# A change to a kernel

A Trainium2 kernel in raw Bass. Each change is traced through the code before it is run; then its result is given, and at the end why.

## The inputs

From the reference program:

~~~python
D_MODEL = 1024
BATCH = 1
SEQ = 512
DEPTH = 2
GRID_W = 64
CTX_LEN = 256
N_MIXERS = 3
RW_HEAD = 64
RW_HEADS = D_MODEL // RW_HEAD
RW_DECAY_LORA = 64
RW_AAA_LORA = 64
RW_GATE_LORA = 128
AT_HEAD = 128
AT_Q_HEADS = D_MODEL // AT_HEAD
AT_KV_HEADS = 2
Q_BLOCK = 128
ROPE_BASE = 10000.0
NA_HEAD = 64
NA_HEADS = D_MODEL // NA_HEAD
WIN_H = 8
WIN_W = 16
D_FF = -(-8 * D_MODEL // (3 * 256)) * 256
N_RWKV = len(range(0, DEPTH, N_MIXERS))
N_GQA = len(range(1, DEPTH, N_MIXERS))
N_NA = len(range(2, DEPTH, N_MIXERS))
RMS_EPS = 1e-6
LNX_EPS = 64e-5
NORM_EPS = 1e-12
kernel_name = "hybrid_rwkv7_gqa_natten_prefix_dit"
~~~

The reference program's inputs, by name, type and shape:

~~~text
x: float32 [1, 512, 1024]
c: float32 [1, 1024]
ctx: float32 [1, 256, 1024]
c_ctx: float32 [1024]
mod_w: float32 [2, 1024, 6144]
mod_b: float32 [2, 6144]
norm_mix: float32 [2, 1024]
norm_ffn: float32 [2, 1024]
ff_w1: float32 [2, 1024, 2816]
ff_w3: float32 [2, 1024, 2816]
ff_w2: float32 [2, 2816, 1024]
rw_mu: float32 [1, 6, 1024]
rw_wr: float32 [1, 1024, 1024]
rw_wk: float32 [1, 1024, 1024]
rw_wv: float32 [1, 1024, 1024]
rw_wo: float32 [1, 1024, 1024]
rw_w0: float32 [1, 2, 1024]
rw_w1: float32 [1, 2, 1024, 64]
rw_w2: float32 [1, 2, 64, 1024]
rw_a0: float32 [1, 2, 1024]
rw_a1: float32 [1, 2, 1024, 64]
rw_a2: float32 [1, 2, 64, 1024]
rw_g1: float32 [1, 1024, 128]
rw_g2: float32 [1, 128, 1024]
rw_kk: float32 [1, 1024]
rw_ka: float32 [1, 1024]
rw_rk: float32 [1, 16, 64]
rw_lnx_g: float32 [1, 1024]
rw_lnx_b: float32 [1, 1024]
at_wq: float32 [1, 1024, 1024]
at_wk: float32 [1, 1024, 256]
at_wv: float32 [1, 1024, 256]
at_wo: float32 [1, 1024, 1024]
at_gq: float32 [1, 128]
at_gk: float32 [1, 128]
na_wqkv: float32 [0, 1024, 3072]
na_wo: float32 [0, 1024, 1024]
na_gq: float32 [0, 64]
na_gk: float32 [0, 64]
na_rpb: float32 [0, 16, 15, 31]
~~~

## The kernel

This version passes the check below. Parts that the changes do not touch are left out, as marked.

~~~python
from contextlib import ExitStack
import numpy as np
import concourse.bass as bass
from concourse import mybir
F32 = mybir.dt.float32
F32R = mybir.dt.float32r
ALU = mybir.AluOpType
ACT = mybir.ActivationFunctionType
AX = mybir.AxisListType.X
P = 128
D = 1024
CT = D // P
CTX, LAT = 256, 512
TOK = CTX + LAT
SEGS = ((0, CTX), (CTX, LAT))
# ... lines 16 to 34 left out
    def __init__(self, eng, sem):
        self.eng, self.sem, self.off, self.n, self.outer = eng, sem, 0, 0, []
# ... lines 37 to 47 left out
def signal(eng, ins, sem, value):
    ins.then_inc(sem, 1)
    eng.wait_ge(sem, value)
# ... lines 51 to 62 left out
    def __init__(self, nc, ctx):
        self.nc, self.ctx, self.count = nc, ctx, 0
    def sb(self, name, shape):
        return self.ctx.enter_context(self.nc.sbuf_tensor(name, shape, F32))
    def sem(self, name):
        return self.ctx.enter_context(self.nc.semaphore(name))
# ... lines 69 to 72 left out
    def __init__(self, c, ctx, d, name, deep):
        sb = lambda n, s: ctx.enter_context(c.nc.sbuf_tensor(f"{name}_{n}", s, F32))
        sem = lambda n: ctx.enter_context(c.nc.semaphore(f"{name}_{n}"))
        self.c, self.nc, self.deep = c, c.nc, deep
        self.raw = [sb(f"raw{s}", [P, 4, MOD_W]) for s in range(deep)]
        self.row = sb("row", [P, MOD_W])
        self.loaded = [sem(f"loaded{s}") for s in range(deep)]
        self.product, self.copied, self.turned, self.stored = (sem(n) for n in ("product", "row_copied", "turned", "stored"))
        self.src = d["mod_w"].rearrange("l (k p) e -> l p k e", p=P)
        self.first = 0
# ... lines 83 to 87 left out
        l, at = n // (MOD_BLOCKS // 2), n % (MOD_BLOCKS // 2) * MOD_W
# ... lines 89 to 109 left out
    def copy(self, act, n):
        m = n - self.first
        act.wait_ge(self.product, 2 * m + 2)
        need(act, self.turned, m)
        self.nc.scalar.copy(self.row[:], self.bank(m)[:, 0:MOD_W]).then_inc(self.copied, 1)
# ... lines 115 to 117 left out
        mod = c.mod[:].rearrange("p l m r -> p (l m) r")
# ... lines 119 to 125 left out
def opening(c, d, a, spilled):
    nc = c.nc
    T = TOK // P
    with ExitStack() as ctx:
        sb = lambda n, s: ctx.enter_context(nc.sbuf_tensor(n, s, F32))
        sem = lambda n: ctx.enter_context(nc.semaphore(n))
        rows = [sb(f"par_rows{n}", [P, P]) for n in range(3)]
        xt, xs, h = sb("xt", [P, T, D]), sb("x_scaled", [P, T, D]), sb("x_channels", [P, CT, TOK])
        squares, std = sb("x_squares", [P, T]), sb("x_std", [P, T])
# ... lines 135 to 139 left out
        squared, rooted, inverted, scaled = (sem(n) for n in ("x_squared", "x_rooted", "x_inverted", "x_was_scaled"))
# ... lines 141 to 161 left out
        with nc.Block() as block:
# ... lines 163 to 277 left out
            def _(act):
# ... lines 279 to 282 left out
                for t in range(T):
                    if t in (0, 2):
                        act.wait_ge(x_loaded[t // 2], 16)
                    nc.scalar.activation(xs[:, t, :], xt[:, t, :], ACT.Square, accum_out=squares[:, t:t + 1]).then_inc(squared, 1)
                act.wait_ge(squared, T)
                nc.scalar.activation(std[:], squares[:], ACT.Sqrt, scale=1.0 / D, bias=c.eps[:, 0:1]).then_inc(rooted, 1)
# ... lines 289 to 291 left out
                for k in range(CT):
                    act.wait_ge(s_turned, k + 1)
                    nc.scalar.activation(a[:, k, 1:CTX + 1], scaled_bank(k)[0][:, 0:CTX], ACT.Identity,
                                         scale=c.gain[:, 0, 0, 1, k:k + 1], bias=c.mod[:, 0, k, 1:2]).then_inc(a_ctx, 1)
# ... lines 296 to 361 stand in the diff
        self.nc = c.nc
        self.raw, self.hi, self.lo = sb("raw", F32), sb("hi", F32R), sb("lo", F32R)
        self.loaded, (self.rounded, self.rest, self.product) = c.weight_sems[0:2], c.weight_sems[2:5]
        self.at, self.loads = c.weight_units, c.weight_loads
        c.weight_units, c.weight_loads = c.weight_units + units, [c.weight_loads[s] + loads[s] for s in range(2)]
# ... lines 367 to 376 left out
    def subtract(self, eng, n, s, k_tiles):
        eng.wait_ge(self.rounded, self.at + n + 1)
# ... lines 379 to 381 left out
def three_passes(pe, out, w, x, first, last):
    pe.matmul(out, w[0], x[0], start=first, stop=False)
    pe.matmul(out, w[0], x[1], start=False, stop=False)
    return pe.matmul(out, w[1], x[0], start=False, stop=last)
def rwkv_inputs(c, d, a, xx, hidden, full, dram):
    nc = c.nc
    with ExitStack() as ctx:
        sb = lambda n, s, dt=F32: ctx.enter_context(nc.sbuf_tensor(n, s, dt))
        sem = lambda n: ctx.enter_context(nc.semaphore(n))
        w = SplitWeights(c, ctx, "proj", CT, 3 * (CT + 1), (15, 14))
        mods = Modulation(c, ctx, d, "mod1", 3)
        mods.first = MOD_EARLY
# ... lines 394 to 407 left out
        def mods_after(u):
            counts = [4 if n % (CT + 1) == CT else 1 for n in range(UNITS - 1)] + [0]
            first = MOD_EARLY + AHEAD + sum(counts[:u])
            return list(range(first, min(first + counts[u], MOD_BLOCKS)))
        class Unit:
            def __init__(self, first, i=0):
                if isinstance(i, int):
                    first, i = first + 2 * i, 0
                self.i, self.n, self.s = i, first + 2 * i, first % 2
                self.loads = first // 2 + i + (1 if first >= (CT, 2 * CT + 1)[self.s] else 0)
                self.first = first
# ... lines 419 to 534 left out
                    def shift(self, k):
                        v.tensor_tensor(xx[:, k, :], a[:, k, 0:PAD], a[:, k, 2:PAD + 2], ALU.add).then_inc(shifted, 1)
                        dve.wait_ge(shifted, 2 * k + 1)
                        v.scalar_tensor_tensor(xx[:, k, :], xx[:, k, :], 0.5, a[:, k, 1:PAD + 1], ALU.mult, ALU.subtract)\
                            .then_inc(shifted, 1)
                        dve.wait_ge(shifted, 2 * k + 2)
# ... lines 541 to 593 left out
            def _(pool):
                class Pool(Part):
                    eng = pool
                    def mix(self, q, k, s):
                        m = CT * q + k
                        pool.wait_ge(mix_rounded, m + 1)
                        signal(pool, nc.gpsimd.tensor_tensor(column(mix_lo[q % 2], k), full[s][:],
                                                             column(mix_hi[q % 2], k).bitcast(F32), ALU.subtract), mix_rest, m + 1)
                schedule(Pool())
# ... lines 603 to 606 left out
    def __init__(self, g):
        self.g, self.t, self.j = g, g // PER_PAIR, g % PER_PAIR
        self.third, self.parity, self.pair = g % 3, g % 2, self.t % 2
        self.lowest = (GROUP * self.j, (0, 8, 4)[self.j])
# ... lines 611 to 615 left out
    def __init__(self):
        self.total, self.number, self.key = {}, {}, {}
# ... lines 618 to 623 left out
def recurrence(c, d, dram, hidden, full):
    nc = c.nc
    with ExitStack() as ctx:
        sb = lambda n, s: ctx.enter_context(nc.sbuf_tensor(n, s, F32))
        sem = lambda n: ctx.enter_context(nc.semaphore(n))
# ... lines 629 to 642 left out
        ident, centre = sb("ident_heads", [P, CH]), sb("centre_heads", [P, CH])
# ... lines 644 to 656 left out
        tables, masks_loaded, stored = sem("head_tables"), sem("masks_loaded"), sem("pair_stored")
# ... lines 658 to 671 left out
        before = lambda e: ep[0][:, :, 0:CH] if e == 0 else ep[1][:, :, 1:]
# ... lines 673 to 971 left out
        with nc.Block() as block:
# ... lines 973 to 1201 left out
                    def spread(self, bank, norm):
                        for i in range(TOK // P):
                            for h in range(2):
                                mm = pe.matmul(tokens_of(bank)[half(h), i * P:(i + 1) * P],
                                               norm[:, 2 * i + h:2 * i + h + 1].to_broadcast([P, CH]), c.ident[:],
                                               start=True, stop=True)
                        return mm
# ... lines 1209 to 1356 left out
            def _(act):
                a = nc.scalar
                class Act(Part):
# ... lines 1360 to 1386 left out
                    def feature(self, t, name):
# ... lines 1388 to 1397 left out
                        elif name in ("sigmoid0", "sigmoid1", "sigmoid2", "sigmoid3"):
# ... lines 1399 to 1405 left out
                            ins = a.activation(dst[:], tokens_of(work(use, "side", t, name.replace("sigmoid", "map"))), ACT.Sigmoid,
                                               bias=col((PW0, PW0 + CT, PA0, PA0 + CT)[m], t))
# ... lines 1408 to 1428 left out
                        elif name == "y_root":
                            after(act, use, t, "y_sum")
                            ins = a.activation(norm_y[:], work(use, "side", t, "y_sum")[:, 0:2 * (TOK // P)], ACT.Sqrt,
                                               scale=1.0 / CH, bias=c.eps[:, 1:2])
# ... lines 1433 to 1436 left out
            def _(pool):
                g = nc.gpsimd
                class Pool(Part):
# ... lines 1440 to 1463 left out
                    def feature(self, t, name):
# ... lines 1465 to 1467 left out
                        if name in ("b_gate0", "b_gate1"):
                            e = int(name[6])
                            after(pool, use, t, f"key_gate{e}", "kk_scale")
                            ins = g.tensor_tensor(b_in[s][e][:], b_in[s][e][:], kk[:], ALU.mult)
                        elif name in ("k_gate0", "k_gate1"):
                            e = int(name[6])
                            after(pool, use, t, f"key_gate{e}")
                            ins = g.tensor_tensor(k_in[s][e][:], k_in[s][e][:], k_s[s][:], ALU.mult)
                        elif name == "k_sum":
                            after(pool, use, t, "k_gate0", "k_gate1", "kk_sum")
                            ins = g.tensor_tensor(tmp[:], k_in[s][0][:], k_in[s][1][:], ALU.add)
                        elif name in ("r_decay0", "r_decay1"):
# ... lines 1480 to 1484 left out
                            ins = g.tensor_tensor(ar[s][e][:, :, 1, :], chunks(r_s[s]), through(e), ALU.mult)
# ... lines 1486 to 1489 left out
                                ins = g.tensor_copy(ends[s][:, 1, :], ep[1][:, :, 0:1].rearrange("p n o -> p (n o)"))
                        ins.then_inc(features["pool"], 1)
# ... lines 1492 to 1498 stand in the diff
    with ExitStack() as ctx:
        w = SplitWeights(c, ctx, name, CT, CT, (CT // 2, CT // 2))
        added = ctx.enter_context(nc.semaphore(f"{name}_added"))
        if from_dram:
            x_hi, x_lo, h_loaded = (ctx.enter_context(nc.semaphore(f"{name}_{n}")) for n in (
                "rhs_rounded", "rhs_rest", "residual_loaded"))
            x_loaded = [ctx.enter_context(nc.semaphore(f"{name}_rhs_loaded{n}")) for n in range(2)]
            whole = ctx.enter_context(nc.sbuf_tensor(f"{name}_rhs", [P, CT, TOK], F32))
        view = weight.rearrange("(k p) e -> p k e", p=P)
        with nc.Block() as block:
            @block.sync
            def _(sp):
                def pair(i):
                    for s in range(2):
                        cols = slice(s * P, s * P + P) if isinstance(i, int) else bass.ds((2 * i + s) * P, P)
                        w.load(sp, 2 * i + s, s, view[:, :, cols])
                        if from_dram and isinstance(i, int):
                            part = slice(4 * s, 4 * s + 4)
                            sp.dma_start(whole[:, part, :], from_dram[0][:, part, :]).then_inc(x_loaded[s], 16)
                    if from_dram and isinstance(i, int):
                        sp.dma_start(h[:], from_dram[1]).then_inc(h_loaded, 16)
                by_two(sp, 0, CT // 2, pair)
            @block.tensor
            def _(pe):
                def pair(i):
                    for s in range(2):
                        n = 2 * i + s
                        pe.wait_ge(w.rest, w.at + n + 1)
# ... lines 1527 to 1534 left out
                        mm.then_inc(w.product, 1)
                by_two(pe, 0, CT // 2, pair)
            @block.scalar
            def _(act):
                def pair(i):
                    for s in range(2):
                        w.round(act, 2 * i + s, s, i, CT)
                        if from_dram and isinstance(i, int):
# ... lines 1543 to 1549 stand in the diff
                    dve.wait_ge(w.product, w.at + m + 1)
                    for q, (at, width) in enumerate(segs):
                        r = 1 if at == 0 else 0
# ... lines 1553 to 1568 left out
                    dve.wait_ge(h_loaded, 16)
                    by_two(dve, 1, CT // 2, pair)
                else:
# ... lines 1572 to 1578 stand in the diff
    HT = FT // 2
    UP, UNITS = 2 * HT, 2 * HT + CT
    at0 = segs[0][0]
    with ExitStack() as ctx:
# ... lines 1583 to 1589 stand in the diff
            "activated", "multiplied", "g_rounded", "g_rest", "added"))
        up = [d[n][layer].rearrange("(k p) e -> p k e", p=P) for n in ("ff_w1", "ff_w3")]
        down = d["ff_w2"][layer].rearrange("(k p) e -> p k e", p=P)
# ... lines 1593 to 1601 left out
        with nc.Block() as block:
            @block.sync
            def _(sp):
                def tile(half, m, parity):
                    col = (half * HT + m) * P
                    cols = slice(col, col + P) if isinstance(m, int) else bass.ds(col, P)
                    for s in range(2):
                        w.load(sp, UNITS * half + 2 * m + s, s, up[s][:, :, cols])
                def outputs(half, j):
                    for s in range(2):
                        col = (2 * j + s) * P
                        cols = slice(col, col + P) if isinstance(j, int) else bass.ds(col, P)
                        w.load(sp, UNITS * half + UP + 2 * j + s, s, down[:, half * HT:(half + 1) * HT, cols])
# ... lines 1615 to 1626 stand in the diff
                                                  (hi[:, k, at:at + width], lo[:, k, at:at + width]),
                                                  k == 0, k == CT - 1)
                        mm.then_inc(w.product, 1)
                def outputs(half, j):
                    for s in range(2):
                        pe.wait_ge(w.rest, w.at + UNITS * half + UP + 2 * j + s + 1)
                        if not isinstance(j, int):
                            pe.wait_ge(added, ns * (CT * half + 2 * j + s - 1))
                        for k in range(HT):
# ... lines 1636 to 1639 left out
                            for q, (at, width) in enumerate(segs):
                                g = slice(at - at0, at - at0 + width)
                                mm = three_passes(pe, c.bank[4 + 2 * s + q][:, 0:width],
                                                  (w.hi[s][:, k, :], w.lo[s][:, k, :]),
# ... lines 1644 to 1649 stand in the diff
                def finish(half, m, parity, s):
                    t = HT * half + m
                    if s == 0:
                        act.wait_ge(w.product, w.at + UNITS * half + 2 * m + 1)
# ... lines 1654 to 1661 left out
                               g_rounded, t + 1)
                def tile(half, m, parity):
                    for s in range(2):
# ... lines 1665 to 1679 stand in the diff
                    t = HT * half + m
                    dve.wait_ge(w.product, w.at + UNITS * half + 2 * m + 2)
                    dve.wait_ge(activated, t + 1)
                    for q, (at, width) in enumerate(segs):
                        g = slice(at - at0, at - at0 + width)
                        ins = nc.vector.tensor_tensor(prod[:, g], c.bank[4 * parity + 2 + q][:, 0:width], silu[:, g], ALU.mult)
# ... lines 1686 to 1691 left out
                def add(half, m, s):
                    dve.wait_ge(w.product, w.at + UNITS * half + UP + m + 1)
# ... lines 1694 to 1699 left out
                def tile(half, m, parity):
                    for s in range(2):
                        w.subtract(dve, UNITS * half + 2 * m + s, s, CT)
# ... lines 1703 to 1710 stand in the diff
                    for s in range(2):
                        w.subtract(dve, UNITS * half + UP + 2 * j + s, s, HT)
                        if not isinstance(j, int):
# ... lines 1714 to 1723 stand in the diff
    with ExitStack() as ctx:
# ... lines 1725 to 1738 stand in the diff
        wk = d["at_wk"][0].rearrange("(k p) e -> p k e", p=P)
        wq = d["at_wq"][0].rearrange("(k p) e -> p k e", p=P)
        def segs_of(n):
            return SEGS if isinstance(n, int) and n < KV_HEADS else SEGS[1:]
        def steps(eng, step, order=None):
# ... lines 1744 to 1753 left out
        with nc.Block() as block:
            @block.sync
            def _(sp):
                sp.dma_start(wv[:], d["at_wv"][0].rearrange("(k p) e -> p k e", p=P)).then_inc(v_loaded, 16)
                for s in range(2):
                    w.load(sp, s, s, wk[:, :, s * P:(s + 1) * P])
                for t, s in ((cos, "k_cos"), (sin, "k_sin"), (swap, "k_swap")):
                    sp.dma_start(t[:], d[s]).then_inc(tables, 16)
                with sp.Fori(0, HEADS // 2) as i:
                    for s in range(2):
                        w.load(sp, 2 * i + s + KV_HEADS, s, wq[:, :, bass.ds((2 * i + s) * P, P)])
# ... lines 1765 to 1782 stand in the diff
                        pe.wait_ge(w.rest, w.at + n + 1)
                        need(pe, copied, n - 1)
                        for kt in range(CT):
# ... lines 1786 to 1789 left out
                        mm.then_inc(w.product, 1)
                    if there(n - 1):
                        pe.wait_ge(squared, n)
# ... lines 1793 to 1796 left out
                        mm.then_inc(summed, 1)
                    if there(n - 2):
                        if isinstance(n, int) and n == KV_HEADS:
                            pe.wait_ge(tables, 48)
                        pe.wait_ge(normed, n - 1)
                        need(pe, rotated, n - 2)
                        for b in range(2):
                            mm = pe.matmul(c.bank[4][half(b), 0:LAT], swap[half(b), half(b)], raw[s][half(b), CTX:TOK],
                                           start=True, stop=True)
                        mm.then_inc(swapped, 1)
# ... lines 1807 to 1820 stand in the diff
                    if there(n - 1):
                        act.wait_ge(summed, n)
                        need(act, normed, n - 1)
                        for at, width in segs_of(n - 1):
                            ins = nc.scalar.activation(std[:, at:at + width], c.bank[5 + (at > 0)][:, 0:width], ACT.Sqrt,
                                                       scale=1.0 / P, bias=c.eps[:, 0:1])
                        ins.then_inc(rooted, 1)
                    if there(n):
                        act.wait_ge(w.product, w.at + n + 1)
# ... lines 1830 to 1833 left out
                        signal(act, ins, copied, n + 1)
                        at = segs_of(n)[0][0]
                        nc.scalar.activation(sq[s][:, at:], raw[s][:, at:], ACT.Square).then_inc(squared, 1)
# ... lines 1837 to 1844 stand in the diff
                        w.subtract(pool, n + 1, 1 - s, CT)
                steps(pool, step)
            @block.vector
            def _(dve):
                order = Order(dve, order_sem)
                v_ = nc.vector
                def step(n, s, i=None):
# ... lines 1852 to 1865 left out
                    if there(n - 1):
                        at = segs_of(n - 1)[0][0]
                        gain = PGK if at == 0 else PGQ
                        dve.wait_ge(rooted, n)
                        order(v_.reciprocal(std[:, at:], std[:, at:]))
# ... lines 1871 to 1877 stand in the diff
    QT = LAT // P
    T = TOK // P
# ... lines 1880 to 1883 left out
    with ExitStack() as ctx:
        sb = lambda n, s: ctx.enter_context(nc.sbuf_tensor(n, s, F32))
        sem = lambda n: ctx.enter_context(nc.semaphore(n))
# ... lines 1887 to 1889 left out
        scored, maxed, expd, scaled, turned, copied, out_ready, out_rounded, out_rest, order = (
# ... lines 1891 to 1896 left out
        with nc.Block() as block:
# ... lines 1898 to 1938 left out
            def _(act):
# ... lines 1940 to 1944 left out
                def copy(n):
                    h, at = n // QT, n % QT * P
                    act.wait_ge(turned, n + 1)
                    need(act, out_ready, h - 1)
                    signal(act, nc.scalar.copy(pt[h % 2][:, :, at:at + P].rearrange("p (b s) t -> p b s t", b=2),
                                               c.banks[:, 4:6, 0:HALF].rearrange("p b (s t) -> p b s t", t=P)), copied, n + 1)
# ... lines 1951 to 1964 left out
            def _(dve):
                step = Order(dve, order)
                v_ = nc.vector
# ... lines 1968 to 1972 left out
                def scale(n):
                    s = n % 3
                    dve.wait_ge(expd, n + 1)
                    step(v_.reciprocal(rec[:, s:s + 1], den[:, s:s + 1]))
                    signal(dve, v_.tensor_scalar(prob[s][:], prob[s][:], rec[:, s:s + 1], None, ALU.mult), scaled, n + 1)
                def rest(h):
# ... lines 1979 to 1990 left out
def store(c, h, out):
    nc = c.nc
    T = LAT // P
    with ExitStack() as ctx:
        y = ctx.enter_context(nc.sbuf_tensor("y_rows", [P, T, D], F32))
        turned, copied, stored = (ctx.enter_context(nc.semaphore(n)) for n in ("out_turned", "out_turned_copied", "stored"))
        rows = out[0].rearrange("(t p) e -> t p e", p=P)
        with nc.Block() as block:
            @block.tensor
            def _(pe):
                for t in range(T):
                    for q in range(2):
                        n = 2 * t + q
                        if n >= 4:
                            pe.wait_ge(copied, n - 3)
                        for k in range(4):
                            mm = pe.transpose(c.bank[n % 4][:, k * P:(k + 1) * P],
                                              h[:, 4 * q + k, CTX + t * P:CTX + (t + 1) * P], c.ident[:])
                        mm.then_inc(turned, 1)
            @block.vector
            def _(dve):
                for n in range(2 * T):
                    dve.wait_ge(turned, n + 1)
                    nc.vector.tensor_copy(y[:, n // 2, 512 * (n % 2):512 * (n % 2) + 512], c.bank[n % 4][:])\
                        .then_inc(copied, 1)
            @block.sync
            def _(sp):
                for t in range(T):
                    sp.wait_ge(copied, 2 * t + 2)
                    sp.dma_start(rows[t], y[:, t, :]).then_inc(stored, 16)
                sp.wait_ge(stored, 16 * T)
def backbone(nc, d, out):
    with ExitStack() as ctx:
        c = Core(nc, ctx)
        c.banks = ctx.enter_context(nc.psum_tensor("banks", [P, 8, 512], F32))
        c.bank = [c.banks[:, n, :] for n in range(8)]
        c.pair = [c.banks[:, n:n + 2, :].rearrange("p b s -> p (b s)") for n in (4, 6)]
        c.ident, c.ones_head, c.ones = c.sb("ident", [P, P]), c.sb("ones_head", [P, P]), c.sb("ones", [P, P])
        c.fold = c.sb("fold", [P, 2])
        c.par, c.mod, c.gain = c.sb("par", [P, NPAR]), c.sb("mod", [P, 2, 48, 2]), c.sb("gain", [P, 2, 2, 2, CT])
        c.cond, c.eps = c.sb("cond", [P, CT, 32]), c.sb("eps", [P, 2])
        rkv_dram = [nc.dram_tensor(n, [P, CT, TOK], F32, kind="Internal").ap() for n in ("r_all", "k_all", "v_all", "mixed_all")]
# ... lines 2033 to 2041 stand in the diff
        with nc.sbuf_tensor("hidden", [P, 3, TOK], F32) as hidden, nc.sbuf_tensor("mix_full0", [P, PAD], F32) as full0, \
                nc.sbuf_tensor("mix_full1", [P, PAD], F32) as full1:
            full = (full0, full1)
            with nc.sbuf_tensor("shifted", [P, CT, PAD], F32) as xx, nc.sbuf_tensor("normed", [P, CT, PAD + 2], F32) as a:
                opening(c, d, a, spill)
# ... lines 2047 to 2061 stand in the diff
        "rw_ka", "rw_rk", "rw_lnx_g", "rw_lnx_b", "at_wq", "at_wk", "at_wv", "at_wo", "at_gq", "at_gk"]
def shape_tables():
    f = np.float32
# ... lines 2065 to 2103 left out
~~~

## The check

Each version is built for the chip and then run in the instruction-level simulator with its race detector on. The run must end, and the outputs must be finite and agree with the reference within bounds. A version can fail by a data race, a semaphore race, a deadlock, NaN or inf, wrong values, a read of memory that it has not written, or a refusal by the build. The simulator fills memory that was never written with NaN and refuses most reads of bytes that still belong to an earlier tile.

## Change 1, to the kernel above

~~~diff
--- before.py
+++ after.py
@@ -296,66 +296,89 @@
                 for n in (8, 9):
                     mods.copy(act, n)
 class Norm:
-    def __init__(self, c, ctx, name, h, layer, kind, hi, lo, segs):
-        sb = lambda n, s: ctx.enter_context(c.nc.sbuf_tensor(f"{name}_{n}", s, F32))
-        self.c, self.h, self.layer, self.kind, self.hi, self.lo, self.segs = c, h, layer, kind, hi, lo, segs
-        self.std, self.scaled = sb("std", [P, TOK]), sb("scaled", [P, 2, TOK])
-        self.full = sb("full", [P, 2, TOK])
-        (self.squared, self.summed, self.rooted, self.inverted, self.normed, self.written, self.rounded,
-         self.rest) = c.norm_sems
-        self.tiles, self.before = CT * c.norms, c.norm_segs
-        c.norms, c.norm_segs = c.norms + 1, c.norm_segs + len(segs)
-        self.number = c.norms
+    SUMS, LATENT, CONTEXT = 6, 4, 5
+    def __init__(self, c, h, layer, kind, hi, lo, segs):
+        self.c, self.nc, self.h, self.layer, self.kind, self.hi, self.lo, self.segs = c, c.nc, h, layer, kind, hi, lo, segs
         self.at0 = segs[0][0]
-        self.banks = {CTX: c.bank[6], 0: c.bank[7]}
+        self.blocks = range(self.at0 // P, TOK // P)
+        self.x, self.pool_sum, self.rows = c.norm_x, c.norm_acc, c.norm_rows
+        (self.squared, self.pooled, self.summed, self.rooted, self.inverted, self.spread_done, self.normed, self.rounded,
+         self.rest_lat, self.rest_ctx) = c.norm_sems
+        self.number, self.steps, self.ctx_tiles = c.norms, c.norm_steps, c.norm_ctx
+        self.tiles = CT * self.number
+        c.norms, c.norm_steps = c.norms + 1, c.norm_steps + CT * len(segs)
+        c.norm_ctx += CT if len(segs) > 1 else 0
+    def clear(self, pool):
+        self.nc.gpsimd.memset(self.pool_sum[:], 0.0).then_inc(self.pooled, 1)
+    def square(self, act, m, s):
+        act.wait_ge(self.pooled, 7 * self.number + 1 + m)
+        act.activation(self.x[:, s:s + 1, self.at0:], self.h[:, bass.ds(m, 1), self.at0:], ACT.Square).then_inc(self.squared, 1)
+    def accumulate(self, pool, m, s):
+        pool.wait_ge(self.squared, self.tiles + 1 + m)
+        pool.wait_ge(self.pooled, 7 * self.number + 1 + m)
+        pool.tensor_tensor(self.pool_sum[:, self.at0:], self.pool_sum[:, self.at0:], self.x[:, s, self.at0:], ALU.add)\
+            .then_inc(self.pooled, 1)
+    def table(self, act):
+        act.activation(self.rows[:, CT - 1:CT], self.c.eps[:, 0:1], ACT.Sqrt)
+    def last_squares(self, act):
+        for b in range(2):
+            act.activation(self.x[:, b, self.at0:], self.h[:, CT - 2 + b, self.at0:], ACT.Square).then_inc(self.squared, 1)
+    def sums(self, pe):
+        c, bank = self.c, self.c.bank[self.SUMS]
+        pe.wait_ge(self.pooled, 7 * (self.number + 1))
+        for n, i in enumerate(self.blocks):
+            pe.matmul(bank[:, n:n + 1], self.pool_sum[:, i * P:(i + 1) * P], c.ones[:, 0:1], start=True, stop=False,
+                      skip_group_check=True)
+        for b in range(2):
+            pe.wait_ge(self.squared, self.tiles + CT - 1 + b)
+            for n, i in enumerate(self.blocks):
+                mm = pe.matmul(bank[:, n:n + 1], self.x[:, b, i * P:(i + 1) * P], c.ones[:, 0:1], start=False, stop=(b == 1),
+                               skip_group_check=True)
+        mm.then_inc(self.summed, 1)
+    def root(self, act):
+        n = len(self.blocks)
+        act.wait_ge(self.summed, self.number + 1)
+        act.activation(self.rows[:, 0:n], self.c.bank[self.SUMS][:, 0:n], ACT.Sqrt, scale=1.0 / D, bias=self.c.eps[:, 0:1])\
+            .then_inc(self.rooted, 1)
+    def invert(self, dve):
+        n = len(self.blocks)
+        dve.wait_ge(self.rooted, self.number + 1)
+        dve.reciprocal(self.rows[:, 0:n], self.rows[:, 0:n]).then_inc(self.inverted, 1)
+    def spread(self, pe):
+        pe.wait_ge(self.inverted, self.number + 1)
+        for n, i in enumerate(self.blocks):
+            out = self.spread_of(0 if i < CTX // P else CTX)
+            at = i * P if i < CTX // P else i * P - CTX
+            mm = pe.matmul(out[:, at:at + P], self.rows[:, n:n + 1].to_broadcast([P, P]), self.c.ident[:], start=True, stop=True)
+        mm.then_inc(self.spread_done, 1)
+    def spread_of(self, at):
+        return self.c.bank[self.CONTEXT if at == 0 else self.LATENT]
+    def scale(self, dve, k):
+        dve.wait_ge(self.spread_done, self.number + 1)
+        if k >= 3:
+            dve.wait_ge(self.rest_lat, self.tiles + k - 2)
+        for at, n in self.segs:
+            r = 1 if at == 0 else 0
+            dve.scalar_tensor_tensor(self.x[:, k % 3, at:at + n], self.h[:, k, at:at + n],
+                                     self.c.gain[:, self.layer, self.kind, r, k:k + 1], self.spread_of(at)[:, 0:n],
+                                     ALU.mult, ALU.mult).then_inc(self.normed, 1)
+    def shift(self, k, at):
+        return self.c.mod[:, self.layer, 24 * self.kind + k, (1 if at == 0 else 0):(2 if at == 0 else 1)]
+    def high(self, act, k):
+        for q, (at, n) in enumerate(self.segs):
+            act.wait_ge(self.normed, self.steps + len(self.segs) * k + q + 1)
+            act.activation(self.hi[:, k, at:at + n], self.x[:, k % 3, at:at + n], ACT.Identity, bias=self.shift(k, at))\
+                .then_inc(self.rounded, 1)
+    def low(self, eng, k, at):
+        q, n = (len(self.segs) - 1, LAT) if at else (0, CTX)
+        eng.wait_ge(self.rounded, self.steps + len(self.segs) * k + q + 1)
+        eng.scalar_tensor_tensor(self.lo[:, k, at:at + n], self.x[:, k % 3, at:at + n], self.shift(k, at),
+                                 self.hi[:, k, at:at + n].bitcast(F32), ALU.add, ALU.subtract)\
+            .then_inc(self.rest_lat if at else self.rest_ctx, 1)
     def ready(self, pe, k):
-        pe.wait_ge(self.rest, self.tiles + k + 1)
-    def sums(self, pe):
-        for k in range(CT):
-            pe.wait_ge(self.squared, self.tiles + k + 1)
-            for at, n in self.segs:
-                mm = pe.matmul(self.banks[at][:, 0:n], self.c.ones[:], self.full[:, k % 2, at:at + n],
-                               start=(k == 0), stop=(k == CT - 1))
-            mm.then_inc(self.summed, 1)
-    def squares(self, act):
-        for k in range(CT):
-            if k >= 2:
-                act.wait_ge(self.summed, self.tiles + k - 1)
-            signal(act, act.activation(self.full[:, k % 2, self.at0:], self.h[:, k, self.at0:], ACT.Square),
-                   self.squared, self.tiles + k + 1)
-    def write(self, act):
-        c, ns, at0 = self.c, len(self.segs), self.at0
-        act.wait_ge(self.summed, self.tiles + CT)
-        for at, n in self.segs:
-            act.activation(self.std[:, at:at + n], self.banks[at][:, 0:n], ACT.Sqrt, scale=1.0 / D,
-                           bias=c.eps[:, 0:1]).then_inc(self.rooted, 1)
-        for k in range(CT):
-            act.wait_ge(self.normed, self.tiles + k + 1)
-            if k >= 2:
-                act.wait_ge(self.rest, self.tiles + k - 1)
-            for at, n in self.segs:
-                r = 1 if at == 0 else 0
-                act.activation(self.full[:, k % 2, at:at + n], self.scaled[:, k % 2, at:at + n], ACT.Identity,
-                               scale=c.gain[:, self.layer, self.kind, r, k:k + 1],
-                               bias=c.mod[:, self.layer, 24 * self.kind + k, r:r + 1]).then_inc(self.written, 1)
-            act.wait_ge(self.written, CT * self.before + ns * (k + 1))
-            act.copy(self.hi[:, k, at0:TOK], self.full[:, k % 2, at0:]).then_inc(self.rounded, 1)
-    def scale(self, dve):
-        ns, at0 = len(self.segs), self.at0
-        def scale(k):
-            if k >= 2:
-                dve.wait_ge(self.written, CT * self.before + ns * (k - 1))
-            dve.tensor_tensor(self.scaled[:, k % 2, at0:], self.h[:, k, at0:], self.std[:, at0:], ALU.mult)\
-                .then_inc(self.normed, 1)
-        dve.wait_ge(self.rooted, self.before + ns)
-        signal(dve, dve.reciprocal(self.std[:, at0:], self.std[:, at0:]), self.inverted, self.number)
-        scale(0)
-        for k in range(CT):
-            if k + 1 < CT:
-                scale(k + 1)
-            dve.wait_ge(self.rounded, self.tiles + k + 1)
-            dve.tensor_tensor(self.lo[:, k, at0:TOK], self.full[:, k % 2, at0:], self.hi[:, k, at0:TOK].bitcast(F32),
-                              ALU.subtract).then_inc(self.rest, 1)
+        pe.wait_ge(self.rest_lat, self.tiles + k + 1)
+        if len(self.segs) > 1:
+            pe.wait_ge(self.rest_ctx, self.ctx_tiles + k + 1)
 class SplitWeights:
     def __init__(self, c, ctx, name, k_tiles, units, loads):
         sb = lambda n, dt: [ctx.enter_context(c.nc.sbuf_tensor(f"{name}_{n}{s}", [P, k_tiles, P], dt)) for s in range(2)]
@@ -1492,7 +1515,7 @@
                 pool.wait_ge(tables, 6)
                 pool.wait_ge(masks_loaded, 64)
                 schedule(Pool())
-def dense(c, name, weight, hi, lo, segs, h, layer, gate_row, from_dram=None):
+def dense(c, name, weight, hi, lo, segs, h, layer, gate_row, norm, from_dram=None):
     nc = c.nc
     ns = len(segs)
     at0 = segs[0][0]
@@ -1543,7 +1566,17 @@
                             act.wait_ge(x_loaded[s], 16)
                             for k in range(4 * s, 4 * s + 4):
                                 signal(act, nc.scalar.copy(hi[:, k, at0:TOK], whole[:, k, at0:TOK]), x_hi, k + 1)
+                        if not isinstance(i, int):
+                            act.wait_ge(added, ns * (2 * i + s - 1))
+                            norm.square(act, 2 * i + s - 2, s)
                 by_two(act, 0, CT // 2, pair)
+                norm.table(act)
+            @block.gpsimd
+            def _(pool):
+                norm.clear(pool)
+                with pool.Fori(1, CT // 2) as i:
+                    for s in range(2):
+                        norm.accumulate(pool, 2 * i + s - 2, s)
             @block.vector
             def _(dve):
                 def add(m, s):
@@ -1572,7 +1605,7 @@
                     by_two(dve, 0, CT // 2, pair)
                 add(CT - 2, 0)
                 add(CT - 1, 1)
-def feed_forward(c, d, h, hi, lo, layer, segs):
+def feed_forward(c, d, h, hi, lo, layer, segs, norm, following=None):
     nc = c.nc
     name = f"ffn{layer}"
     ns = len(segs)
@@ -1583,7 +1616,6 @@
         sb = lambda n, s: ctx.enter_context(nc.sbuf_tensor(f"{name}_{n}", s, F32))
         sem = lambda n: ctx.enter_context(nc.semaphore(f"{name}_{n}"))
         w = SplitWeights(c, ctx, name, HT, 2 * UNITS, (UNITS, UNITS))
-        norm = Norm(c, ctx, f"norm_{name}", h, layer, 1, hi, lo, segs)
         g_hi, g_lo = (ctx.enter_context(nc.sbuf_tensor(f"{name}_{n}", [P, HT, TOK - at0], F32R)) for n in ("g_hi", "g_lo"))
         silu, prod = sb("silu", [P, TOK - at0]), sb("gated", [P, TOK - at0])
         activated, multiplied, g_rounded, g_rest, added = (sem(n) for n in (
@@ -1615,12 +1647,23 @@
                 halves(sp, tile, outputs)
             @block.tensor
             def _(pe):
+                def first_tile():
+                    for k in range(CT):
+                        norm.ready(pe, k)
+                        for s in range(2):
+                            if k == 0:
+                                pe.wait_ge(w.rest, w.at + s + 1)
+                            for q, (at, width) in enumerate(segs):
+                                mm = three_passes(pe, c.bank[2 * s + q][:, 0:width], (w.hi[s][:, k, :], w.lo[s][:, k, :]),
+                                                  (hi[:, k, at:at + width], lo[:, k, at:at + width]), k == 0, k == CT - 1)
+                            if k == CT - 1:
+                                mm.then_inc(w.product, 1)
                 def tile(half, m, parity):
+                    if isinstance(m, int) and half == 0:
+                        return first_tile()
                     for s in range(2):
                         pe.wait_ge(w.rest, w.at + UNITS * half + 2 * m + s + 1)
                         for k in range(CT):
-                            if isinstance(m, int) and half == s == 0:
-                                norm.ready(pe, k)
                             for q, (at, width) in enumerate(segs):
                                 mm = three_passes(pe, c.bank[4 * parity + 2 * s + q][:, 0:width],
                                                   (w.hi[s][:, k, :], w.lo[s][:, k, :]),
@@ -1644,6 +1687,7 @@
                                                   (g_hi[:, k, g], g_lo[:, k, g]), k == 0, k == HT - 1)
                         mm.then_inc(w.product, 1)
                 norm.sums(pe)
+                norm.spread(pe)
                 halves(pe, tile, outputs)
             @block.scalar
             def _(act):
@@ -1665,15 +1709,33 @@
                         w.round(act, UNITS * half + 2 * m + s, s, UNITS // 2 * half + m, CT)
                         if not isinstance(m, int):
                             finish(half, m - 1, 1 - parity, s)
-                        elif half == 0 and s == 1:
-                            norm.write(act)
+                        elif half == 0 and s == 0:
+                            norm.high(act, 0)
+                        elif half == 0:
+                            for k in range(1, CT):
+                                norm.high(act, k)
                 def outputs(half, j):
                     for s in range(2):
                         w.round(act, UNITS * half + UP + 2 * j + s, s, UNITS // 2 * half + HT + j, HT)
                         if isinstance(j, int):
                             finish(half, HT - 1, 0, s)
-                norm.squares(act)
+                        elif half and following:
+                            act.wait_ge(added, ns * (CT + 2 * j + s - 1))
+                            following.square(act, 2 * j + s - 2, s)
+                norm.last_squares(act)
+                norm.root(act)
                 halves(act, tile, outputs)
+                if following:
+                    following.table(act)
+            @block.gpsimd
+            def _(pool):
+                for k in range(CT):
+                    norm.low(pool, k, CTX)
+                if following:
+                    following.clear(pool)
+                    with pool.Fori(1, CT // 2) as j:
+                        for s in range(2):
+                            following.accumulate(pool, 2 * j + s - 2, s)
             @block.vector
             def _(dve):
                 def multiply(half, m, parity):
@@ -1703,8 +1765,14 @@
                         if isinstance(m, int):
                             if half:
                                 add(0, CT - 2 + s, s)
-                            elif s == 1:
-                                norm.scale(dve)
+                            elif s == 0:
+                                norm.scale(dve, 1)
+                            else:
+                                for k in range(CT):
+                                    if k + 2 < CT:
+                                        norm.scale(dve, k + 2)
+                                    if ns > 1:
+                                        norm.low(dve, k, 0)
                         elif s == 1:
                             multiply(half, m - 1, 1 - parity)
                 def outputs(half, j):
@@ -1714,10 +1782,12 @@
                             add(half, 2 * j - 2 + s, s)
                         elif s == 1:
                             multiply(half, HT - 1, 0)
+                norm.invert(dve)
+                norm.scale(dve, 0)
                 halves(dve, tile, outputs)
                 for s in range(2):
                     add(1, CT - 2 + s, s)
-def qkv(c, d, h, hi, lo, q, k, v):
+def qkv(c, d, h, hi, lo, q, k, v, norm):
     nc = c.nc
     NH = KV_HEADS + HEADS
     KVD = KV_HEADS * P
@@ -1725,14 +1795,16 @@
         sb = lambda n, s: ctx.enter_context(nc.sbuf_tensor(n, s, F32))
         sem = lambda n: ctx.enter_context(nc.semaphore(n))
         w = SplitWeights(c, ctx, "qk_w", CT, NH, (NH // 2, NH // 2))
-        norm = Norm(c, ctx, "norm1", h, 1, 0, hi, lo, SEGS)
+        V_BANKS = (0, 1, 2, 3, 6, 7)
         wv = sb("wv", [P, CT, KVD])
         wv_hi, wv_lo = (ctx.enter_context(nc.sbuf_tensor(n, [P, CT, KVD], F32R)) for n in ("wv_hi", "wv_lo"))
         cos, sin, swap = sb("cos", [P, LAT]), sb("sin", [P, LAT]), sb("swap", [P, P])
         raw = [sb(f"qk_raw{s}", [P, TOK]) for s in range(2)]
         sq = [sb(f"qk_sq{s}", [P, TOK]) for s in range(2)]
         std, turned = sb("qk_std", [P, TOK]), sb("qk_turned", [P, LAT])
-        tables, v_loaded, v_rounded, v_rest = sem("rope_loaded"), sem("wv_loaded"), sem("wv_rounded"), sem("wv_rest")
+        first, second = slice(0, CT // 2), slice(CT // 2, CT)
+        tables, v_loaded, v_rounded = sem("rope_loaded"), sem("wv_loaded"), sem("wv_rounded")
+        v_rest = [sem(f"wv_rest{n}") for n in range(2)]
         v_product, v_copied = sem("v_product"), sem("v_copied")
         copied, squared, summed, rooted, normed, swapped, rotated, order_sem = (sem(n) for n in (
             "qk_copied", "qk_squared", "qk_summed", "qk_rooted", "qk_normed", "qk_swapped", "qk_rotated", "qk_dve_order"))
@@ -1765,18 +1837,17 @@
             @block.tensor
             def _(pe):
                 norm.sums(pe)
-                pe.wait_ge(v_rest, 1)
-                for t in range(TOK // P):
-                    if t >= 2:
-                        pe.wait_ge(v_copied, t - 1)
-                    at = slice(t * P, (t + 1) * P)
-                    for kt in range(CT):
-                        if t == 0:
-                            norm.ready(pe, kt)
-                        mm = three_passes(pe, c.bank[6 + t % 2][:, 0:KVD],
-                                          (hi[:, kt, at], lo[:, kt, at]),
+                norm.spread(pe)
+                for kt in range(CT):
+                    norm.ready(pe, kt)
+                    if kt % (CT // 2) == 0:
+                        pe.wait_ge(v_rest[kt // (CT // 2)], 1)
+                    for t in range(TOK // P):
+                        at = slice(t * P, t * P + P)
+                        mm = three_passes(pe, c.bank[V_BANKS[t]][:, 0:KVD], (hi[:, kt, at], lo[:, kt, at]),
                                           (wv_hi[:, kt, :], wv_lo[:, kt, :]), kt == 0, kt == CT - 1)
-                    mm.then_inc(v_product, 1)
+                        if kt == CT - 1:
+                            mm.then_inc(v_product, 1)
                 pe.wait_ge(v_copied, TOK // P)
                 def step(n, s, i=None):
                     if there(n):
@@ -1807,14 +1878,17 @@
                 steps(pe, step)
             @block.scalar
             def _(act):
-                norm.squares(act)
+                norm.last_squares(act)
+                norm.root(act)
                 act.wait_ge(v_loaded, 16)
-                nc.scalar.copy(wv_hi[:], wv[:]).then_inc(v_rounded, 1)
+                for part in (first, second):
+                    nc.scalar.copy(wv_hi[:, part, :], wv[:, part, :]).then_inc(v_rounded, 1)
+                for k_tile in range(CT):
+                    norm.high(act, k_tile)
                 w.round(act, 0, 0, 0, CT)
-                norm.write(act)
                 for t in range(TOK // P):
                     act.wait_ge(v_product, t + 1)
-                    signal(act, nc.scalar.copy(v[:, t, :], c.bank[6 + t % 2][:, 0:KVD]), v_copied, t + 1)
+                    signal(act, nc.scalar.copy(v[:, t, :], c.bank[V_BANKS[t]][:, 0:KVD]), v_copied, t + 1)
                 def step(n, s, i=None):
                     if not isinstance(n, int) or n + 1 < NH:
                         w.round(act, n + 1, 1 - s, pair_of(n, s, i), CT)
@@ -1837,8 +1911,11 @@
                 steps(act, step)
             @block.gpsimd
             def _(pool):
-                pool.wait_ge(v_rounded, 1)
-                signal(pool, nc.gpsimd.tensor_tensor(wv_lo[:], wv[:], wv_hi[:].bitcast(F32), ALU.subtract), v_rest, 1)
+                pool.wait_ge(v_rounded, 2)
+                nc.gpsimd.tensor_tensor(wv_lo[:, second, :], wv[:, second, :], wv_hi[:, second, :].bitcast(F32), ALU.subtract)\
+                    .then_inc(v_rest[1], 1)
+                for k_tile in range(CT):
+                    norm.low(pool, k_tile, CTX)
                 w.subtract(pool, 0, 0, CT)
                 def step(n, s, i=None):
                     if not isinstance(n, int) or n + 1 < NH:
@@ -1871,7 +1948,16 @@
                         x = raw[1 - s]
                         signal(dve, v_.scalar_tensor_tensor(x[:, at:], x[:, at:], c.par[:, gain:gain + 1], std[:, at:],
                                                             ALU.mult, ALU.mult), normed, n)
-                norm.scale(dve)
+                norm.invert(dve)
+                norm.scale(dve, 0)
+                dve.wait_ge(v_rounded, 1)
+                v_.tensor_tensor(wv_lo[:, first, :], wv[:, first, :], wv_hi[:, first, :].bitcast(F32), ALU.subtract)\
+                    .then_inc(v_rest[0], 1)
+                norm.scale(dve, 1)
+                for k_tile in range(CT):
+                    if k_tile + 2 < CT:
+                        norm.scale(dve, k_tile + 2)
+                    norm.low(dve, k_tile, 0)
                 steps(dve, step, order)
 def attend(c, q, k, v, o_hi, o_lo):
     nc = c.nc
@@ -2033,9 +2119,9 @@
         spill = nc.dram_tensor("residual", [P, CT, TOK], F32, kind="Internal").ap()
         both, latent = SEGS, SEGS[1:]
         c.spilled, c.first_loaded = c.sem("tokens_spilled"), c.sem("first_pair_loaded")
-        c.norms, c.norm_segs = 0, 0
+        c.norms, c.norm_steps, c.norm_ctx = 0, 0, 0
         c.norm_sems = [c.sem(f"norm_{n}") for n in (
-            "squared", "summed", "rooted", "inverted", "normed", "written", "rounded", "rest")]
+            "squared", "pooled", "summed", "rooted", "inverted", "spread", "normed", "rounded", "rest_lat", "rest_ctx")]
         c.weight_sems = [c.sem(f"weights_{n}") for n in ("loaded0", "loaded1", "rounded", "rest", "product")]
         c.weight_units, c.weight_loads = 0, [0, 0]
         wide = lambda n, dt=F32: nc.sbuf_tensor(n, [P, CT, TOK], dt)
@@ -2047,15 +2133,17 @@
                 rwkv_inputs(c, d, a, xx, hidden, full, rkv_dram)
             recurrence(c, d, rkv_dram, hidden, full)
         h = c.sb("residual_stream", [P, CT, TOK])
+        c.norm_x, c.norm_acc, c.norm_rows = c.sb("norm_x", [P, 3, TOK]), c.sb("norm_squares", [P, TOK]), c.sb("norm_rows", [P, CT])
         with wide("operand_hi", F32R) as hi, wide("operand_lo", F32R) as lo:
-            dense(c, "rwkv_out", d["rw_wo"][0], hi, lo, both, h, 0, 16, from_dram=(rkv_dram[3], spill))
-            feed_forward(c, d, h, hi, lo, 0, both)
+            norms = [Norm(c, h, layer, kind, hi, lo, segs) for layer, kind, segs in ((0, 1, both), (1, 0, both), (1, 1, latent))]
+            dense(c, "rwkv_out", d["rw_wo"][0], hi, lo, both, h, 0, 16, norms[0], from_dram=(rkv_dram[3], spill))
+            feed_forward(c, d, h, hi, lo, 0, both, norms[0], norms[1])
             with nc.sbuf_tensor("q_heads", [P, HEADS, LAT], F32) as q, nc.sbuf_tensor("k_heads", [P, KV_HEADS, TOK], F32) as k, \
                     nc.sbuf_tensor("v_rows", [P, TOK // P, KV_HEADS * P], F32) as v:
-                qkv(c, d, h, hi, lo, q, k, v)
+                qkv(c, d, h, hi, lo, q, k, v, norms[1])
                 attend(c, q, k, v, hi[:, :, CTX:TOK], lo[:, :, CTX:TOK])
-            dense(c, "att_out", d["at_wo"][0], hi, lo, latent, h, 1, 16)
-            feed_forward(c, d, h, hi, lo, 1, latent)
+            dense(c, "att_out", d["at_wo"][0], hi, lo, latent, h, 1, 16, norms[2])
+            feed_forward(c, d, h, hi, lo, 1, latent, norms[2])
         store(c, h, out)
 _INS = ["x", "c", "ctx", "c_ctx", "mod_w", "mod_b", "norm_mix", "norm_ffn", "ff_w1", "ff_w3", "ff_w2", "rw_mu", "rw_wr",
         "rw_wk", "rw_wv", "rw_wo", "rw_w0", "rw_w1", "rw_w2", "rw_a0", "rw_a1", "rw_a2", "rw_g1", "rw_g2", "rw_kk",
~~~

### Trace

1. Inventory, in the diff's order.
 - `Norm` is rewritten. Buffers are `norm_x` [P,3,TOK], `norm_acc` [P,TOK] and `norm_rows` [P,CT]. Banks are 6 (sums), 4 and 5 (spread). There are ten semaphores, `rest` being split in two.
 - `dense`: Act squares and Pool accumulates tiles 0..5; `table` preloads Sqrt.
 - `feed_forward`: the private norm goes. It gains `first_tile`, `norm.spread`, high/low/scale interleaving, Pool lows and the squares of the following norm.
 - `qkv`: `V_BANKS` (0,1,2,3,6,7), `wv_lo` in halves, `v_rest` of two semaphores, loops reordered to kt outside t.
 - `backbone`: counters, semaphores, shared buffers, three norms, new arguments.

2. `pooled` counts. `clear` adds 1 and `Fori(1, CT // 2)` gives i=1..3, m=0..5, so 7 per norm, which is the constant used. `square` m waits `7*number+1+m`: for m=0 the clear, for m=2 the clear plus accumulates 0 and 1, for m=5 six increments. Slot s=m%2 is therefore free of accumulate m-2. `accumulate` m waits `squared` at `tiles+1+m` and its own previous add. Both counts have one incrementing engine. The read-after-write on `pool_sum` has a wait. Closed.

3. Is h tile m final when squared? In `dense` Act waits `added` at `ns*(2*i+s-1)`, which is ns*(m+1). In `feed_forward` it is `ns*(CT+2*j+s-1)`, the eight tiles of half 0 plus m+1. PE's kept wait uses the same scale, `CT * half + 2 * j + s - 1`. Act rounds unit 2i+s before waiting, so the DVE can reach the add it waits for. The body of `add` is left out; nothing printed contradicts this.

4. `sums`, with both segments: `blocks` is range(0,6), n=0..5. PE waits `pooled` at 7, 14, 21. The operand shapes are [P,128] stationary and `ones[:, 0:1]` moving, giving [128,1] in column n of bank 6. The first loop is `pe.matmul(bank[:, n:n + 1], self.pool_sum[...], ..., start=True, stop=False, skip_group_check=True)`. The second is the same column with `self.x[:, b, ...]` and `start=False`.
 Question: do six open groups in one bank keep their partial sums? The Trainium skill's PSUM page states that a `first_mm` matmul clears the written bits, not the data, over the entire 2 KiB bank in every quadrant it writes, and that a later matmul without it overwrites where the bit is clear. By hand:
 - n=0 clears bank 6, writes column 0, sets bit 0.
 - n=1 clears bank 6, bit 0 included, writes column 1, sets bit 1.
 - n=5 clears again. Only bit 5 remains set, with columns 0..4 holding data whose bits are clear.
 - b=0, n=0: bit 0 is clear, so column 0 is replaced by the sum over x slot 0 and bit 0 is set. The same holds for columns 1..4. Column 5 adds.
 - b=1: all six bits are set, so all add.
 Columns 0..4 end as the squares of channel tiles 6 and 7 only; the six tiles in `pool_sum` are lost. Column 5 alone is complete. `skip_group_check=True` bears on a group check, not on the bits. No line clears `SUMS` once and then uses `start=False` for the rest.

5. Consequence. `root` takes sqrt of columns 0..n-1 with `scale=1.0 / D`. With two of eight tiles summed, the mean square is about a quarter, the root about half, and its reciprocal about double. For `both`, columns 2..5 are latent blocks, so three of four latent blocks are normalised about twice too large. For `latent`, `blocks` is range(2,6): columns 0..2 are lost and 3 is right. The values stay finite, since both surviving squares and `eps` are nonnegative. The error feeds both gated feed-forwards and `v`, and reaches `store` through h.

6. `spread` banks. Bank 4 holds the latent row, bank 5 the context. Every group is `start=True, stop=True`, so nothing accumulates there. `first_tile` uses banks `2 * s + q`, 0..3. The next tile (parity 1) takes 4..7, but only after `norm.ready(pe, 7)`, hence after every `scale`. Bank 6 is read by `root` before `rooted`, `inverted` and `spread_done`. No bank conflict there.

7. Three-slot `x`. `scale` 3 waits `rest_lat` at `tiles+1`: Pool's `low` 0, which itself waits both `high` segments of k=0. The context half of slot 0 is read by DVE `low(0)`, issued before `scale(3)` on the same strict FIFO. `scale` 7 similarly follows `low` 4. `high` k waits `steps + 2k + q + 1`, and `low` k the matching `rounded`. Across norms, `steps` grows by 16 for both and `ctx_tiles` by 8; consistent.

8. Cycle check in `feed_forward`. Act rounds unit 0, does `high(0)`, rounds unit 1, then `high` 1..7. DVE does `scale(0)`, subtracts unit 0, `scale(1)`, subtracts unit 1, then alternates `scale(k+2)` and `low(k)`. `high(2)` needs only `scale(2)`, issued before `low(0)`. Pool lows follow `rounded`. No cycle appears.

9. Reuse of `pool_sum`. `following.clear` comes after Pool's lows, which need `spread_done`; PE completes in order, so the earlier `sums` has read `pool_sum`. `table` writes column 7 while `root` uses at most 0..5, disjoint.

10. `qkv`. Six V groups sit in six distinct banks, so each start clears only its own; bank 6 has been read by then. DVE forms `wv_lo` first half after `v_rounded` 1, Pool the second after 2. PE waits `v_rest[0]` at kt=0 and `v_rest[1]` at kt=4. Later steps wait `v_copied` at 6. Closed.

11. Operands: Pool touches only SBUF in `low`, `accumulate` and `clear`. A Vector `scale` takes one PSUM tensor input. Both are legal.

12. Weighing. Step 4 occurs on every schedule and raises no error of ordering, space or range. The forecast is that the run ends with finite outputs that differ from the reference, because bank 6's repeated starts discard the partial sums of five columns.

Verdict before the run: it gives wrong values (chance of passing: 6 in 100).

### Result

The version was refused by the build.

~~~text
ValueError: I-20890: Engine Pool is invalid for TensorScalarPtr instruction. Must be DVE. A scalar_tensor_tensor runs only on the Vector engine (DVE), and the compiler refuses the program. Use nc.vector.scalar_tensor_tensor
  line 2140, in backbone: feed_forward(c, d, h, hi, lo, 0, both, norms[0], norms[1])
  line 1730, in feed_forward: @block.gpsimd
  line 1733, in _: norm.low(pool, k, CTX)
  line 375, in low: eng.scalar_tensor_tensor(self.lo[:, k, at:at + n], self.x[:, k % 3, at:at + n], self.shift(k, at),
~~~

## Trying a fix

The build refuses `scalar_tensor_tensor` on Pool. The chain is line 2140, line 1730, line 1733 `norm.low(pool, k, CTX)`, then line 375 in `low`. The change introduced that call; `qkv` repeats it with `k_tile`. Step 11 checked memories, not the instruction. A repair can run these lows on the Vector engine, after each matching `high` and before the slot's next `scale`. A split on Pool would need another intermediate write and wait. Pool's lows also ordered `following.clear` after PE's `sums`, so a wait on `summed` must replace them. Separately, step 4's fault stands behind this refusal: interleaved starts in bank 6 discard partial sums. Finishing each column before the next start cures it without `skip_group_check`.

~~~diff
--- before.py
+++ after.py
@@ -327,12 +327,9 @@
         c, bank = self.c, self.c.bank[self.SUMS]
         pe.wait_ge(self.pooled, 7 * (self.number + 1))
+        pe.wait_ge(self.squared, self.tiles + CT)
         for n, i in enumerate(self.blocks):
-            pe.matmul(bank[:, n:n + 1], self.pool_sum[:, i * P:(i + 1) * P], c.ones[:, 0:1], start=True, stop=False,
-                      skip_group_check=True)
-        for b in range(2):
-            pe.wait_ge(self.squared, self.tiles + CT - 1 + b)
-            for n, i in enumerate(self.blocks):
-                mm = pe.matmul(bank[:, n:n + 1], self.x[:, b, i * P:(i + 1) * P], c.ones[:, 0:1], start=False, stop=(b == 1),
-                               skip_group_check=True)
+            pe.matmul(bank[:, n:n + 1], self.pool_sum[:, i * P:(i + 1) * P], c.ones[:, 0:1], start=True, stop=False)
+            for b in range(2):
+                mm = pe.matmul(bank[:, n:n + 1], self.x[:, b, i * P:(i + 1) * P], c.ones[:, 0:1], start=False, stop=(b == 1))
         mm.then_inc(self.summed, 1)
     def root(self, act):
@@ -1730,6 +1727,5 @@
             @block.gpsimd
             def _(pool):
-                for k in range(CT):
-                    norm.low(pool, k, CTX)
+                pool.wait_ge(norm.summed, norm.number + 1)
                 if following:
                     following.clear(pool)
@@ -1774,4 +1770,5 @@
                                     if ns > 1:
                                         norm.low(dve, k, 0)
+                                    norm.low(dve, k, CTX)
                         elif s == 1:
                             multiply(half, m - 1, 1 - parity)
@@ -1915,6 +1912,4 @@
                 nc.gpsimd.tensor_tensor(wv_lo[:, second, :], wv[:, second, :], wv_hi[:, second, :].bitcast(F32), ALU.subtract)\
                     .then_inc(v_rest[1], 1)
-                for k_tile in range(CT):
-                    norm.low(pool, k_tile, CTX)
                 w.subtract(pool, 0, 0, CT)
                 def step(n, s, i=None):
@@ -1959,4 +1954,5 @@
                         norm.scale(dve, k_tile + 2)
                     norm.low(dve, k_tile, 0)
+                    norm.low(dve, k_tile, CTX)
                 steps(dve, step, order)
 def attend(c, q, k, v, o_hi, o_lo):
~~~

No printed Pool call needs the refused instruction any more. Vector issues `low(k, CTX)` before `scale(k + 3)` waits for it, so no cycle forms, and `rest_lat` counts stay the same. `following.clear` waits until PE has read `pool_sum`. Each bank 6 column is complete before the next start clears written bits. No buffer or semaphore is added. The remaining risk is in parts never yet built: SBUF space, left-out helpers, or a race that the refusal hid. Chance of passing: 77 in 100.

The patched version passed the check.

The run confirms that the build takes the moved lows and that counts, order and values pass; it was the simulator, not a chip. The patch cures the fault. It gives up Pool's share of the lows and the overlap of the `pool_sum` matmuls with the last squares. That bank 6 needed mending was not shown: no run tested the old `sums` alone, nor the new wait on `summed`.

## Why change 1 failed

The rule comes from the message: this form of instruction belongs to the Vector engine alone, whatever memory its operands are in. Before the change `lo` was made by `dve.tensor_tensor(...)`, and the printed `scalar_tensor_tensor` calls were all on Vector. The change's Pool calls in `dense` are a memset and a `tensor_tensor`, and the build got past them.

The trace in hindsight. Step 11 went wrong: "Pool touches only SBUF in `low`, `accumulate` and `clear`... Both are legal." It tested the memory and assumed the opcode. The diff showed `eng.scalar_tensor_tensor` beside `norm.low(pool, k, CTX)`, while the printed Pool instructions of the passing kernel are `tensor_tensor` and `tensor_copy`. Step 12 then forecast a run that ends, although no program was built.

Step 4's fault was not run. By the PSUM page's zero-region rule its arithmetic holds: six `start=True` groups open together in bank 6 lose the pooled part of columns 0..4. The patched version finishes each column before the next start; a later start clears bits, not the finished data.

Step 7 closed the context half of slot 0 on Vector's "strict FIFO". Besides `spread_done`, `scale(3)` waited only on `rest_lat`, which says nothing of the completion of Vector's context `low(0)`. Whether the detector would object was not run. In the patched version Vector also issues the latent low, after the context one, and `scale(3)` waits for its increment.

To carry over. When a change passes the engine in as a parameter or moves an operation onto Pool, check the opcode itself against that engine as well as the operands' memory: `scalar_tensor_tensor` is refused on Pool.
